# A change to a kernel

A Trainium2 kernel in Tile. Each change is traced through the code before it is run; then its result is given, and at the end why.

## The inputs

From the reference program:

~~~python
D_MODEL = 1024
BATCH = 1
SEQ = 512
DEPTH = 1
N_HEADS = 8
HEAD_DIM = 64
V_DIM = 2 * HEAD_DIM
QK_WIDTH = N_HEADS * 2 * HEAD_DIM
D_ATTN = N_HEADS * V_DIM
Q_BLOCK = 128
ROPE_THETA = 10000.0
D_RNN = D_MODEL
N_RNN_BLOCKS = 8
RNN_BLOCK = D_RNN // N_RNN_BLOCKS
CONV_WIDTH = 4
LRU_C = 8.0
D_FF = 4 * D_MODEL
N_BRANCH = 2
IN_COLS = 2 * D_RNN + 2 * QK_WIDTH + D_ATTN + N_BRANCH * D_MODEL
N_MOD = 6
NORM_EPS = 1e-6
kernel_name = "hybrid_rglru_diffattn_gated_block"
_first_inputs = setup_inputs
~~~

The reference program's inputs, by name, type and shape:

~~~text
x: float32 [1, 512, 1024]
c: float32 [1, 1024]
positions: int32 [1, 512]
w_ada: float32 [1, 1024, 6144]
b_ada: float32 [1, 6144]
w_in: float32 [1, 1024, 7168]
conv_w: float32 [1, 4, 1024]
conv_b: float32 [1, 1024]
rglru_wa: float32 [1, 8, 128, 128]
rglru_ba: float32 [1, 1024]
rglru_wx: float32 [1, 8, 128, 128]
rglru_bx: float32 [1, 1024]
rglru_lambda: float32 [1, 1024]
q_norm_gain: float32 [1, 64]
k_norm_gain: float32 [1, 64]
lambda_q1: float32 [1, 64]
lambda_k1: float32 [1, 64]
lambda_q2: float32 [1, 64]
lambda_k2: float32 [1, 64]
subln_gain: float32 [1, 128]
w_proj_rnn: float32 [1, 1024, 1024]
w_proj_attn: float32 [1, 1024, 1024]
w_out: float32 [1, 1024, 1024]
w_ff1: float32 [1, 1024, 4096]
w_ff2: float32 [1, 4096, 1024]
~~~

## The kernel

This version passes the check below.

~~~python
import math
import numpy as np
import concourse.bass as bass
import concourse.tile as tile
from concourse import mybir
from concourse.masks import make_identity, make_causal_mask
F32 = mybir.dt.float32
F32R = mybir.dt.float32r
BF16 = mybir.dt.bfloat16
I32 = mybir.dt.int32
AF = mybir.ActivationFunctionType
ALU = mybir.AluOpType
AX = mybir.AxisListType
P = 128
S = 512
D = 1024
KC = D // P
TB = S // P
NH = 8
EPS = 1e-6
LAM_INIT = 0.8 - 0.6 * math.exp(-0.3 * 0)
PLAN = ("g0/s0 s1/g1 g2/g3 s2/s3/q1 s4 g4 t1/s5 g5/s6 q2 s7 v1 g6/t2 p0/g7/p1 p2/p3/q3 p4/p5/p6/t3/"
        "p7/m0/m1 m2/m3/m4/m5/m6 m7")
UNITS = [4.25, 5.25, 6.0, 6.75, 5.75, 5.25, 1.75, 5.5]
STEPS = 14
OUT_AT = 2
QT0 = 1
ADA = (2, 4)
HP = 130
TABLES = 4
DV0, DV1 = (0,), (0,)
NWARM, NWARM2 = 2, 1
RSQRT_MAGIC = 0x5F3759DF
V_CW, V_CB, V_BA, V_BX, V_LAM, V_BADA, V_SUB = 0, 32, 40, 48, 56, 64, 112
N_VEC = 113
def build(tc, out, x, xT_in, c, pos, vecs, reps, ada, w_xr, w_xr7, w_qk, w_v, w_gr, w_gm, w_lru,
          w_pr, w_pa, w_out, w_ff1, w_ff2):
    nc = tc.nc
    from contextlib import ExitStack
    with ExitStack() as es:
        const = es.enter_context(tc.tile_pool(name="const", bufs=1))
        wpool = es.enter_context(tc.tile_pool(name="w", bufs=3))
        big = es.enter_context(tc.tile_pool(name="big", bufs=1))
        tmp = es.enter_context(tc.tile_pool(name="tmp", bufs=1))
        psum = es.enter_context(tc.tile_pool(name="ps", bufs=1, space=bass.MemoryType.PSUM))
        mix_es = ExitStack()
        mix = mix_es.enter_context(tc.tile_pool(name="mix", bufs=1))
        B_Q, B_Y, B_M, B_H, B_V, B_T, B_A, B_R = 12, 24, 8, 16, 8, 4, 6, 5
        def slot(tag, bufs, name, dt=F32):
            return (big if tag in "mh" else mix).tile([P, S], dt, name=name, tag=tag, bufs=bufs)
        def t_(name, dt=F32, tag="t"):
            return (tmp if tag == "t" else mix).tile([P, S], dt, name=name, tag=tag,
                                                     bufs=dict(t=B_T, a=B_A, r=B_R)[tag])
        def tiny(name, n, dt=F32):
            return tmp.tile([P, n], dt, name=name, tag=f"s{n}", bufs=4 if n >= 32 else 12)
        def bank(name, tag="mm", bufs=4, dt=F32):
            return psum.tile([P, S], dt, name=name, tag=tag, bufs=bufs)
        def rsqrt(dst, src, n, mul, eps, name):
            eng = nc.vector
            v = tiny(name + "v", n)
            eng.tensor_scalar(v, src, mul, eps, op0=ALU.mult, op1=ALU.add)
            y = tiny(name + "y0", n, I32)
            eng.tensor_scalar(y, v.bitcast(I32), -0.5, float(RSQRT_MAGIC), op0=ALU.mult, op1=ALU.add)
            y = y.bitcast(F32)
            for it in range(3):
                a = tiny(f"{name}a{it}", n)
                eng.tensor_tensor(a, y, y, op=ALU.mult)
                b = tiny(f"{name}b{it}", n)
                y2 = dst if it == 2 else tiny(f"{name}y{it + 1}", n)
                eng.scalar_tensor_tensor(b, a, -0.5, v, op0=ALU.mult, op1=ALU.mult)
                eng.scalar_tensor_tensor(y2, b, 1.5, y, op0=ALU.add, op1=ALU.mult)
                y = y2
        def after(later, earlier):
            tc.add_manual_dep(later.ins, earlier.ins.name,
                              mybir.DependencyInfo(mybir.DependencyClass.NoSync, mybir.DependencyReason.DATA),
                              reason="activation tables")
        def f32(t):
            return t.bitcast(F32)
        n_unit = [0]
        last_wh = [None]
        def load_w(src, n=1024):
            u = n_unit[0]
            n_unit[0] += 1
            w = wpool.tile([P, 1024], F32, name=f"w{u}", tag="w", bufs=3)
            nc.sync.dma_start(w[:, :n], src)
            wh = wpool.tile([P, 1024], F32R, name=f"wh{u}", tag="wh", bufs=2)
            wl = wpool.tile([P, 1024], F32R, name=f"wl{u}", tag="wl", bufs=2)
            with tc.high_priority(HP):
                i_w = nc.scalar.copy(wh[:, :n], w[:, :n])
                nc.vector.tensor_tensor(wl[:, :n], w[:, :n], f32(wh)[:, :n], op=ALU.subtract)
            last_wh[0] = i_w
            return wh, wl
        def mm3(ps, lh, ll, rh, rl, first, last, more=False):
            nc.tensor.matmul(ps, lh, rh, start=first, stop=False, skip_group_check=more)
            nc.tensor.matmul(ps, lh, rl, start=False, stop=False, skip_group_check=more)
            nc.tensor.matmul(ps, ll, rh, start=False, stop=last, skip_group_check=more)
        def project(src, act, name):
            wh, wl = load_w(src)
            ps = bank(name)
            for k in range(KC):
                c0 = slice(k * P, (k + 1) * P)
                mm3(ps, wh[:, c0], wl[:, c0], act[k][0], act[k][1], k == 0, k == KC - 1)
            return ps
        def split_l(dst, src, h):
            return nc.vector.tensor_tensor(dst, src, f32(h), op=ALU.subtract)
        c_sb = [t_(f"c_sb{i}") for i in range(2)]
        for i in range(2):
            nc.sync.dma_start(c_sb[i][0:1, :], c[:, i * S:(i + 1) * S])
        xt = [[slot("y", B_Y, f"x{i}_{j}") for j in range(2)] for i in range(TB)]
        for i in range(TB):
            for j in range(2):
                nc.sync.dma_start(xt[i][j], x[i][:, j * S:(j + 1) * S])
        vec = const.tile([P, N_VEC], F32, name="vec")
        nc.sync.dma_start(vec, vecs)
        ones = const.tile([P, P], F32, name="ones")
        nc.vector.memset(ones, 1.0)
        eps_t = const.tile([P, 1], F32, name="eps_t")
        nc.vector.memset(eps_t, EPS)
        ident = const.tile([P, P], F32, name="ident")
        make_identity(nc, ident)
        mask = const.tile([P, S], BF16, name="mask")
        nc.vector.memset(mask, 0.0)
        make_causal_mask(nc, mask[:, S - P:], 1e30)
        cb = const.tile([P, D], F32, name="cb")
        for i in range(2):
            pc = bank(f"pc{i}")
            nc.tensor.matmul(pc, ones[0:1, :], c_sb[i][0:1, :], start=True, stop=True)
            last_silu = nc.scalar.activation(cb[:, i * S:(i + 1) * S], pc, AF.Silu)
        warm = tiny("warm", 1)
        after(nc.scalar.activation(warm, eps_t, AF.Sqrt), last_silu)
        bada = const.tile([P, 48], F32, name="bada")
        nc.vector.tensor_copy(bada, vec[:, V_BADA:V_BADA + 48])
        for j in (1, 4):
            nc.vector.tensor_scalar(bada[:, j * 8:j * 8 + 8], vec[:, V_BADA + j * 8:V_BADA + j * 8 + 8],
                                    1.0, None, op0=ALU.add)
        mod = const.tile([P, 48], F32, name="mod")
        def ada_chunk(j, k):
            col = j * 8 + k
            w = wpool.tile([P, D], F32, name=f"ada{col}", tag="w", bufs=3)
            nc.sync.dma_start(w, ada[j, k])
            nc.vector.tensor_tensor_reduce(w, w, cb, 1.0, bada[:, col:col + 1], op0=ALU.mult,
                                           op1=ALU.add, accum_out=mod[:, col:col + 1])
        def ada_halves(j, k, prev=None):
            col = j * 8 + k
            start = bada[:, col:col + 1]
            for i in range(2):
                w = slot("q", B_Q, f"ada{col}_{i}")
                cols = slice(i * S, (i + 1) * S)
                nc.sync.dma_start(w, ada[j, k][:, cols])
                end = mod[:, col:col + 1] if i else tiny(f"adah{col}", 1)
                i_ = nc.vector.tensor_tensor_reduce(w, w, cb[:, cols], 1.0, start, op0=ALU.mult,
                                                    op1=ALU.add, accum_out=end)
                start = end
                if prev is not None:
                    after(i_, prev)
        def mcol(j, k):
            return mod[:, j * 8 + k:j * 8 + k + 1]
        ss = const.tile([P, TB], F32, name="ss")
        ssj = const.tile([P, TB, 2], F32, name="ssj")
        for i in range(TB):
            for j in range(2):
                if j == 0:
                    nc.scalar.activation(t_(f"sqx{i}_{j}"), xt[i][j], AF.Square, accum_out=ssj[:, i, j:j + 1])
                else:
                    nc.vector.tensor_tensor_reduce(t_(f"sqx{i}_{j}", tag="a"), xt[i][j], xt[i][j], 1.0, 0.0,
                                                   op0=ALU.mult, op1=ALU.add, accum_out=ssj[:, i, j:j + 1])
        ada_halves(1, 0)
        def warm_pe(i, prev=None):
            m = nc.tensor.matmul(bank(f"warm{i}", "o", 1), ones, xt[TB - 1][1], start=True, stop=True)
            if prev is not None:
                after(m, prev)
        for i in range(NWARM):
            warm_pe(i)
        nc.vector.tensor_tensor(ss, ssj[:, :, 0], ssj[:, :, 1], op=ALU.add)
        rs = const.tile([P, TB], F32, name="rs")
        rv, ry, ra = (tiny(f"rx{i}", TB) for i in range(3))
        nc.vector.tensor_scalar(rv, ss, 1.0 / D, EPS, op0=ALU.mult, op1=ALU.add)
        nc.scalar.activation(ry, ss, AF.Sqrt, bias=eps_t, scale=1.0 / D)
        nc.vector.reciprocal(ry, ry)
        nc.vector.tensor_tensor(ra, ry, ry, op=ALU.mult)
        nc.vector.scalar_tensor_tensor(ra, ra, -0.5, rv, op0=ALU.mult, op1=ALU.mult)
        nc.vector.scalar_tensor_tensor(rs, ra, 1.5, ry, op0=ALU.add, op1=ALU.mult)
        def bcast_cols(src, name, *where):
            dg = t_(name + "d")
            nc.vector.tensor_tensor(dg.rearrange("p (a b) -> p a b", b=P),
                                    ident[:, None, :].to_broadcast([P, TB, P]),
                                    src[:, :, None].to_broadcast([P, TB, P]), op=ALU.mult)
            pb = bank(name, *where)
            nc.tensor.matmul(pb, ones, dg, start=True, stop=True)
            return pb
        def scale_x(j, cols, dve, p_act=None):
            last = None
            for i in range(TB):
                t = xt[i][j][:, cols]
                if i in dve:
                    last = nc.vector.tensor_scalar(t, t, rs[:, i:i + 1], None, op0=ALU.mult)
                else:
                    i_ = nc.scalar.activation(t, t, AF.Copy, scale=rs[:, i:i + 1])
                    if p_act is not None:
                        after(i_, p_act)
            return last
        first_dve = scale_x(0, slice(0, P), (0, 2))
        ada_halves(0, 0, first_dve)
        NK = 7
        xr_ps = [bank(f"xr{n}", *(("mm", 4) if n < 4 else ("sc", 2) if n < 6 else ("o", 1))) for n in range(NK)]
        h = []
        tables_after, split0 = [], []
        def first_chunk(k):
            if k:
                ada_halves(1, k, split0[0])
                ada_halves(0, k)
            w = load_w(w_xr[k], NK * P)
            pt = bank(f"xT{k}", "tp", 1)
            for i in range(TB):
                tr = nc.tensor.transpose(pt[:, i * P:(i + 1) * P], xt[i][k // 4][:, (k % 4) * P:(k % 4 + 1) * P], ident)
            if k == 0:
                for i in range(NWARM2):
                    warm_pe(NWARM + i, tr)
            hh = slot("h", B_H, f"hh{k}", F32R)
            i_ = nc.scalar.activation(hh, pt, AF.Identity, bias=mcol(0, k), scale=mcol(1, k))
            if k:
                after(i_, last_wh[0])
            f = t_(f"hf{k}")
            i_h = nc.scalar.activation(f, pt, AF.Identity, bias=mcol(0, k), scale=mcol(1, k))
            hl = slot("h", B_H, f"hl{k}", F32R)
            i_l = split_l(hl, f, hh)
            tables_after.append(i_h)
            split0.append(i_l)
            h.append((hh, hl))
            if k < 2:
                if k == 0:
                    scale_x(0, slice(P, 2 * P), DV0, i_h)
                scale_x(k, slice(2 * P if k == 0 else 0, S), DV1, i_h)
            return w
        nxt = first_chunk(0)
        rep = mix.tile([P, 6, 64], F32, name="rep", tag="a", bufs=B_A)
        nc.sync.dma_start(rep, reps)
        pos_i = const.tile([P, TB], I32, name="pos_i")
        nc.sync.dma_start(pos_i, pos)
        for k in range(KC):
            wh, wl = nxt
            if k + 1 < KC:
                nxt = first_chunk(k + 1)
            for n in range(NK):
                c0 = slice(n * P, (n + 1) * P)
                mm3(xr_ps[n], wh[:, c0], wl[:, c0], *h[k], k == 0, k == KC - 1)
        def vtiny(name, n=8):
            return const.tile([P, n], F32, name=name)
        lamv = vec[:, V_LAM:V_LAM + 8]
        ab = vtiny("sp_ab")
        after(nc.scalar.activation(ab, lamv, AF.Abs), tables_after[TABLES])
        ex = vtiny("sp_ex")
        nc.scalar.activation(ex, ab, AF.Exp, scale=-1.0)
        den = vtiny("sp_den")
        nc.vector.tensor_scalar(den, ex, 2.0, None, op0=ALU.add)
        nc.vector.reciprocal(den, den)
        sv = vtiny("sp_s")
        nc.vector.tensor_tensor(sv, ex, den, op=ALU.mult)
        sq = vtiny("sp_sq")
        nc.vector.tensor_tensor(sq, sv, sv, op=ALU.mult)
        pl = vtiny("sp_p")
        nc.vector.tensor_scalar(pl, sq, 1.0 / 15, None, op0=ALU.mult)
        for d in (13, 11, 9, 7, 5, 3):
            nc.vector.scalar_tensor_tensor(pl, pl, 1.0 / d, sq, op0=ALU.add, op1=ALU.mult)
        nc.vector.scalar_tensor_tensor(pl, pl, 1.0, sv, op0=ALU.add, op1=ALU.mult)
        mx = vtiny("sp_mx")
        after(nc.vector.tensor_scalar(mx, lamv, -4.0, 0.0, op0=ALU.mult, op1=ALU.max), split0[TABLES])
        sp4 = vtiny("sp4")
        nc.vector.scalar_tensor_tensor(sp4, pl, 8.0, mx, op0=ALU.mult, op1=ALU.add)
        lam2 = const.tile([P, 2], F32, name="lam2")
        for i in range(2):
            lj = t_(f"lj{i}")[:, :64]
            i_ = nc.vector.tensor_tensor_reduce(lj, rep[:, 2 + 2 * i], rep[:, 3 + 2 * i], 1.0, 0.0,
                                                op0=ALU.mult, op1=ALU.add, accum_out=lam2[:, i:i + 1])
            after(i_, split0[TABLES])
        lame = const.tile([P, 2], F32, name="lame")
        nc.scalar.activation(lame, lam2, AF.Exp)
        nlam = const.tile([P, 1], F32, name="nlam")
        nc.vector.tensor_tensor(nlam, lame[:, 1:2], lame[:, 0:1], op=ALU.subtract)
        nc.vector.tensor_scalar(nlam, nlam, -LAM_INIT, None, op0=ALU.add)
        sg = const.tile([P, 1], F32, name="sg")
        i_ = nc.vector.tensor_scalar(sg, vec[:, V_SUB:V_SUB + 1], 1.0 - LAM_INIT, None, op0=ALU.mult)
        inv_freq = (np.float32(10000.0) ** (-np.arange(0, 64, 2, dtype=np.float32) / np.float32(64))).astype(np.float32)
        posf = const.tile([P, TB], F32, name="posf")
        after(nc.vector.tensor_copy(posf, pos_i), split0[TABLES])
        R = [P, TB, 32]
        def rtile(name):
            return mix.tile(R, F32, name=name, tag="a", bufs=B_A)
        fr = rtile("fr")
        for i in range(32):
            nc.gpsimd.memset(fr[:, :, i:i + 1], float(inv_freq[i]))
        ang = rtile("ang")
        nc.vector.tensor_tensor(ang, fr, posf[:, :, None].to_broadcast(R), op=ALU.mult)
        kk = rtile("kk")
        big_c = 12582912.0
        nc.vector.tensor_scalar(kk, ang, 1.0 / (2 * math.pi), big_c, op0=ALU.mult, op1=ALU.add)
        nc.vector.tensor_scalar(kk, kk, -big_c, None, op0=ALU.add)
        rest = 2 * math.pi
        r2 = lambda t: t.rearrange("p a b -> p (a b)")
        for i, bits in enumerate((5, 13, 21, 45)):
            part = round(rest * 2.0 ** bits) / 2.0 ** bits if i < 3 else rest
            rest -= part
            nc.vector.scalar_tensor_tensor(r2(ang), r2(kk), -part, r2(ang), op0=ALU.mult, op1=ALU.add)
        PI = 3.1415925
        nc.vector.tensor_scalar(ang, ang, PI, -PI, op0=ALU.min, op1=ALU.max)
        half_pi = const.tile([P, 1], F32, name="half_pi")
        nc.vector.memset(half_pi, math.pi / 2)
        sn = rtile("sn")
        nc.scalar.activation(sn, ang, AF.Sin)
        nc.scalar.activation(ang, ang, AF.Abs)
        cs = rtile("cs")
        nc.scalar.activation(cs, ang, AF.Sin, bias=half_pi, scale=-1.0)
        ct = const.tile([P, TB, 2, 64], F32, name="ct")
        st = const.tile([P, TB, 2, 64], F32, name="st")
        gq = rtile("gq").rearrange("p a b -> p (a b)").rearrange("p (a b) -> p a b", b=64)
        nc.vector.tensor_scalar(gq[:, 0], rep[:, 0], -0.125, None, op0=ALU.mult)
        nc.vector.tensor_copy(gq[:, 1], rep[:, 1])
        for m in range(2):
            for hf in range(2):
                g_own = gq[:, m, hf * 32:hf * 32 + 32][:, None, :].to_broadcast(R)
                g_oth = gq[:, m, 32 - hf * 32:64 - hf * 32][:, None, :].to_broadcast(R)
                nc.vector.tensor_tensor(ct[:, :, m, hf * 32:hf * 32 + 32], cs, g_own, op=ALU.mult)
                nc.vector.tensor_tensor(st[:, :, m, hf * 32:hf * 32 + 32], sn, g_oth, op=ALU.mult)
            nc.vector.tensor_scalar(st[:, :, m, 0:32], st[:, :, m, 0:32], -1.0, None, op0=ALU.mult)
        sp8 = vtiny("sp8")
        nc.vector.tensor_scalar(sp8, sp4, -2.0, None, op0=ALU.mult)
        def evac_xr(n, ps):
            t = slot("m", B_M, f"xrs{n}")
            nc.scalar.copy(t, ps)
            return t
        def lru_weights():
            wg = []
            for j in range(2):
                w = wpool.tile([P, 1024], F32, name=f"wg{j}", tag="w", bufs=3)
                nc.sync.dma_start(w, w_lru[j])
                halves = []
                for i in range(2):
                    wh = slot("v", B_V, f"wgh{j}_{i}", F32R)
                    wl = slot("v", B_V, f"wgl{j}_{i}", F32R)
                    nc.scalar.copy(wh, w[:, i * S:(i + 1) * S])
                    split_l(wl, w[:, i * S:(i + 1) * S], wh)
                    halves.append((wh, wl))
                wg.append(halves)
            return wg
        vcol = lambda base, n: vec[:, base + n:base + n + 1]
        def conv(n):
            cw = lambda j: vec[:, V_CW + n * 4 + j:V_CW + n * 4 + j + 1]
            xc = slot("y", B_Y, f"xc{n}")
            nc.scalar.activation(xc, xr[n], AF.Identity, bias=vcol(V_CB, n), scale=cw(3))
            for sft in (1, 2, 3):
                nc.vector.scalar_tensor_tensor(xc[:, sft:], xr[n][:, :S - sft], cw(3 - sft), xc[:, sft:],
                                               op0=ALU.mult, op1=ALU.add)
            return xc
        def gates(n, xc, prev):
            xh = t_(f"xch{n}", F32R)
            nc.scalar.copy(xh, xc)
            xl = t_(f"xcl{n}", F32R)
            split_l(xl, xc, xh)
            c0 = slice(n % 4 * P, (n % 4 + 1) * P)
            pg = [bank(f"pg{j}_{n}", "sc", 2) for j in range(2)]
            for j in range(2):
                mm3(pg[j], wg[j][n // 4][0][:, c0], wg[j][n // 4][1][:, c0], xh, xl, True, True)
            r = slot("y", B_Y, f"r{n}")
            after(nc.scalar.activation(r, pg[0], AF.Sigmoid, bias=vcol(V_BA, n)), prev)
            ig = t_(f"ig{n}", tag="a")
            after(nc.scalar.activation(ig, pg[1], AF.Sigmoid, bias=vcol(V_BX, n)), prev)
            nc.vector.tensor_tensor(xc, ig, xc, op=ALU.mult)
            th = slot("m", B_M, f"th{n}")
            last = nc.scalar.activation(th, r, AF.Tanh, scale=sp4[:, n:n + 1])
            return r, xc, th, last
        def lru_sqrt(n, u, th, prev):
            i = nc.scalar.activation(th, th, AF.Sqrt)
            after(i, prev)
            nc.vector.tensor_tensor(u, u, th, op=ALU.mult)
            return i
        def lru_scan(n, a, u, prev):
            after(nc.scalar.activation(a, a, AF.Exp, scale=sp8[:, n:n + 1]), prev)
            nc.vector.scalar_tensor_tensor(u, a, 1.0, u, op0=ALU.add, op1=ALU.mult)
            nc.vector.tensor_tensor_scan(u, a, u, 0.0, op0=ALU.mult, op1=ALU.add)
            return u
        def gelu_block(n):
            ps = project(w_gr[n], h, f"gr{n}")
            g = slot("y", B_Y, f"gel{n}")
            return g, nc.scalar.activation(g, ps, AF.Gelu_apprx_tanh)
        def y_rnn(n, hs, g):
            nc.vector.tensor_tensor(hs, hs, g, op=ALU.mult)
            yh = slot("y", B_Y, f"yh{n}", F32R)
            nc.scalar.copy(yh, hs)
            yl = slot("y", B_Y, f"yl{n}", F32R)
            split_l(yl, hs, yh)
            return yh, yl
        def run(gen):
            while True:
                try:
                    next(gen)
                except StopIteration as e:
                    return e.value
        def token_major(srcs, name):
            pss = [bank(f"{name}{t}") for t in range(TB)]
            for u in range(4):
                wh, wl = load_w(srcs[u])
                for t in range(TB):
                    tc0 = slice(t * P, (t + 1) * P)
                    for k2 in range(2):
                        k = 2 * u + k2
                        c0 = slice(k2 * S, (k2 + 1) * S)
                        mm3(pss[t], h[k][0][:, tc0], h[k][1][:, tc0], wh[:, c0], wl[:, c0],
                            k == 0, k == KC - 1)
                yield
            return pss
        def v_half(hf):
            pss = yield from token_major(w_v[hf], f"v{hf}_")
            vs = []
            for t in range(TB):
                v = slot("v", B_V, f"vs{hf}_{t}")
                nc.scalar.copy(v, pss[t])
                vs.append(v)
            return vs
        def qk_quarter(qt):
            pss = yield from token_major(w_qk[qt], f"qk{qt}_")
            s2 = tiny(f"qs{qt}", 32)
            rot = []
            v4 = lambda t: t.rearrange("p (m g d) -> p m g d", m=2, g=4)
            g8 = lambda t: t.rearrange("p (a b) -> p a b", b=64)
            for t in range(TB):
                raw = t_(f"raw{qt}_{t}", tag="r")
                nc.scalar.copy(raw, pss[t])
                rot.append(raw)
            for t in range(TB):
                raw = rot[t]
                sqt = t_(f"qsq{qt}_{t}", tag="r")
                nc.scalar.activation(sqt, raw, AF.Square)
                nc.vector.tensor_reduce(s2[:, t * 8:t * 8 + 8], g8(sqt), axis=AX.X, op=ALU.add)
                r4, s4 = v4(raw), v4(sqt)
                for hf in range(2):
                    a, b = slice(hf * 32, hf * 32 + 32), slice(32 - hf * 32, 64 - hf * 32)
                    nc.vector.tensor_tensor(s4[:, :, :, a], r4[:, :, :, b],
                                            st[:, t, :, None, a].to_broadcast([P, 2, 4, 32]), op=ALU.mult)
                nc.vector.tensor_tensor(r4, r4, ct[:, t, :, None, :].to_broadcast([P, 2, 4, 64]), op=ALU.mult)
                nc.vector.tensor_tensor(raw, raw, sqt, op=ALU.add)
            rq = tiny(f"rq{qt}", 32)
            rsqrt(rq, s2, 32, 1.0 / 64, EPS, f"rq{qt}")
            for t in range(TB):
                nc.vector.tensor_tensor(g8(rot[t]), g8(rot[t]),
                                        rq[:, t * 8:t * 8 + 8, None].to_broadcast([P, 8, 64]), op=ALU.mult)
            return rot
        def qk_transpose(qt, rot):
            res = []
            half = [slice(0, 64), slice(64, 128)]
            for j in (0, 2, 1, 3):
                pt = bank(f"qT{qt}_{j}", "tp", 1)
                for t in range(TB):
                    nc.tensor.transpose(pt[:, t * P:(t + 1) * P], rot[t][:, j * P:(j + 1) * P], ident)
                th = t_(f"qh{qt}_{j}", F32R)
                nc.scalar.copy(th, pt)
                tl = t_(f"ql{qt}_{j}", F32R)
                split_l(tl, pt, th)
                for m in range(2):
                    if j < 2:
                        st_ = slot("q", B_Q, f"qs{qt}_{j}_{m}", F32R)
                        nc.sync.dma_start(f32(st_)[half[0]], f32(th)[half[m]])
                        nc.sync.dma_start(f32(st_)[half[1]], f32(tl)[half[m]])
                        res.append(st_)
                    else:
                        pair = []
                        for x_, nm_ in ((th, "kh"), (tl, "kl")):
                            st_ = slot("q", B_Q, f"{nm_}{qt}_{j}_{m}", F32R)
                            nc.sync.dma_start(f32(st_)[half[0]], f32(x_)[half[m]])
                            nc.sync.dma_start(f32(st_)[half[1]], f32(x_)[half[m]])
                            pair.append(st_)
                        res.append(pair)
            return [((res[0], res[1]), (res[2], res[3])), ((res[4], res[5]), (res[6], res[7]))]
        def att(name, dt=F32):
            return t_(name, dt, "a")
        def softmax_step(hd, q, k, i, rr):
            n = (i + 1) * P
            nn = max(n, 256)
            qc = slice(i * P, (i + 1) * P)
            sums = tiny(f"sm{hd}_{i}", 2)
            es_ = []
            ps = [bank(f"sc{hd}_{i}_{m}", "sc", 2) for m in range(2)]
            for m in range(2):
                for r in range(2):
                    nc.tensor.matmul(ps[m][:, :nn], q[m][:, qc], k[m][r][:, :nn], start=r == 0, stop=r == 1)
            for m in range(2):
                nm = tiny(f"nm{hd}_{i}_{m}", 1)
                e = att(f"e{hd}_{i}_{m}")
                nc.vector.tensor_tensor_reduce(e[:, :n], ps[m][:, :n], mask[:, S - n:], 1.0, 1e30,
                                               op0=ALU.add, op1=ALU.min, accum_out=nm)
                nc.scalar.activation(e[:, :n], e[:, :n], AF.Exp, bias=nm, scale=-1.0,
                                     accum_out=sums[:, m:m + 1])
                es_.append(e)
            rc = rr[:, 2 * i:2 * i + 2]
            nc.vector.reciprocal(rc, sums)
            cc = tiny(f"cc{hd}_{i}", 1)
            nc.vector.scalar_tensor_tensor(cc, sums[:, 0:1], nlam, rc[:, 1:2], op0=ALU.mult, op1=ALU.mult)
            nc.vector.scalar_tensor_tensor(es_[0][:, :n], es_[1][:, :n], cc, es_[0][:, :n],
                                           op0=ALU.mult, op1=ALU.add)
            return es_[0]
        def weights_t(hd, a, i):
            n = (i + 1) * P
            pt = bank(f"aT{hd}_{i}", "tp", 1)
            for j in range(i + 1):
                nc.tensor.transpose(pt[:, j * P:(j + 1) * P], a[:, j * P:(j + 1) * P], ident)
            aT = att(f"aTs{hd}_{i}")
            if i % 2:
                nc.scalar.copy(aT[:, :n], pt[:, :n])
            else:
                nc.vector.tensor_copy(aT[:, :n], pt[:, :n])
            return aT
        def value_step(aT, i, v, vc, po):
            n = (i + 1) * P
            for j in range(i + 1):
                nc.tensor.matmul(po[:, i * P:n], aT[:, j * P:(j + 1) * P], v[j][:, vc * P:(vc + 1) * P],
                                 start=(j == 0), stop=(j == i))
        def head_norm(hd, po, rr):
            o1 = t_(f"o1{hd}")
            os_ = tiny(f"os{hd}", 4)
            nc.scalar.copy(o1, po)
            osq = t_(f"osq{hd}")
            for t in range(TB):
                nc.scalar.activation(osq[:, t * P:(t + 1) * P], o1[:, t * P:(t + 1) * P], AF.Square,
                                     accum_out=os_[:, t:t + 1])
            r0 = rr[:, 0:8:2]
            o2 = tiny(f"o2{hd}", 4)
            nc.vector.tensor_tensor(o2, r0, r0, op=ALU.mult)
            nc.vector.tensor_tensor(o2, o2, os_, op=ALU.mult)
            orr = tiny(f"or{hd}", 4)
            rsqrt(orr, o2, 4, 1.0 / P, EPS, f"or{hd}")
            nc.vector.tensor_tensor(orr, orr, r0, op=ALU.mult)
            o3 = lambda t: t.rearrange("p (a b) -> p a b", b=P)
            nc.vector.tensor_tensor(o3(o1), o3(o1), orr[:, :, None].to_broadcast([P, TB, P]), op=ALU.mult)
            return o1
        def head_out(hd, o1):
            pt = bank(f"yT{hd}", "tp", 1)
            for t in range(TB):
                nc.tensor.transpose(pt[:, t * P:(t + 1) * P], o1[:, t * P:(t + 1) * P], ident)
            yh = slot("y", B_Y, f"yah{hd}", F32R)
            nc.scalar.activation(yh, pt, AF.Copy, scale=sg)
            yl = slot("y", B_Y, f"yal{hd}", F32R)
            nc.vector.scalar_tensor_tensor(yl, pt, sg, f32(yh), op0=ALU.mult, op1=ALU.subtract)
            return yh, yl
        xr = [evac_xr(n, xr_ps[n]) for n in range(NK)]
        xr.append(evac_xr(NK, project(w_xr7, h, "xr7")))
        wg = lru_weights()
        qk0 = run(qk_quarter(0))
        gel, xcs = [], []
        for n in range(KC):
            gel.append(gelu_block(n))
            xcs.append(conv(n))
        lg = []
        gv = v_half(0)
        for n in range(KC):
            if n % 2 == 0:
                next(gv)
            lg.append(gates(n, xcs[n], gel[-1][1]))
            if n == QT0:
                qk0 = qk_transpose(0, qk0)
        v0 = run(gv)
        sqs = [lru_sqrt(n, lg[n][1], lg[n][2], lg[-1][3]) for n in range(KC)]
        y_att = [None] * NH
        th0, m0, th1 = [], [], []
        qks, vs = {0: qk0}, {0: v0}
        yr = []
        def gate(n, th):
            ps = project(w_gm[n], h, f"gm{n}")
            nc.scalar.activation(th, ps, AF.Tanh, scale=0.5)
            return th
        def gate0(n):
            th0.append(gate(n, slot("m", B_M, f"m0_{n}")))
        def proj_rnn(n):
            pp = project(w_pr[n], yr, f"pr{n}")
            nc.vector.scalar_tensor_tensor(th0[n], th0[n], 1.0, pp, op0=ALU.add, op1=ALU.mult)
            m0.append(th0[n])
        def fill():
            rot = {}
            for group in PLAN.split("/"):
                for op in group.split():
                    o, n = op[0], int(op[1:])
                    if o == "g":
                        gate0(n)
                    elif o == "s":
                        hs = lru_scan(n, lg[n][0], lg[n][1], sqs[-1])
                        yr.append(y_rnn(n, hs, gel[n][0]))
                    elif o == "q":
                        rot[n] = yield from qk_quarter(n)
                    elif o == "t":
                        qks[n] = qk_transpose(n, rot.pop(n))
                    elif o == "v":
                        vs[n] = yield from v_half(n)
                    elif o == "p":
                        proj_rnn(n)
                        ada_chunk(ADA[0], n)
                    elif o == "m":
                        th1.append(gate(KC + n, slot("y", B_Y, f"thg{KC + n}")))
                        ada_chunk(ADA[1], n)
                if o not in "qv":
                    yield
        def heads():
            todo, out_ = [], None
            for hd in range(NH):
                while hd // 2 not in qks or hd // 4 not in vs:
                    yield "need"
                q, k = qks[hd // 2][hd % 2]
                rr = tiny(f"rr{hd}", 8)
                po = None
                for i in range(TB):
                    a = softmax_step(hd, q, k, i, rr)
                    yield hd
                    if i == 0:
                        po = bank(f"po{hd}", "o", 1)
                    if i == OUT_AT and out_ is not None:
                        y_att[hd - 1] = head_out(hd - 1, out_)
                    for d in todo:
                        d()
                        yield hd
                    aT = []
                    todo = [lambda hd=hd, a=a, i=i, aT=aT: aT.append(weights_t(hd, a, i)),
                            lambda i=i, aT=aT, hd=hd, po=po: value_step(aT[0], i, vs[hd // 4], hd % 4, po)]
                for d in todo:
                    d()
                    yield hd
                todo = []
                out_ = head_norm(hd, po, rr)
                yield hd
            y_att[NH - 1] = head_out(NH - 1, out_)
        fl = fill()
        cost = 0.0
        for hd in heads():
            if hd == "need":
                next(fl, None)
                continue
            cost += UNITS[hd] / STEPS
            while cost > 0:
                next(fl, None)
                cost -= 1.0
        for _ in fl:
            pass
        mg = []
        for n in range(KC):
            pp = project(w_pa[n], y_att, f"pa{n}")
            ada_chunk(3, n)
            th = t_(f"mg{n}")
            nc.vector.scalar_tensor_tensor(th, th1[n], 1.0, pp, op0=ALU.add, op1=ALU.mult)
            nc.vector.tensor_tensor(th, th, m0[n], op=ALU.add)
            mh = slot("y", B_Y, f"mh{n}", F32R)
            nc.scalar.copy(mh, th)
            ml = slot("q", B_Q, f"ml{n}", F32R)
            split_l(ml, th, mh)
            mg.append((mh, ml))
        g1h = const.tile([P, 8], F32, name="g1h")
        nc.vector.tensor_scalar(g1h, mod[:, 16:24], 0.5, None, op0=ALU.mult)
        x1, hu = [], []
        acc = t_("acc", tag="a")
        for n in range(KC):
            po = project(w_out[n], mg, f"wo{n}")
            xo = t_(f"xo{n}", tag="r")
            nc.sync.dma_start(xo, xT_in[n])
            t = slot("m", B_M, f"x1_{n}")
            nc.vector.scalar_tensor_tensor(t, po, g1h[:, n:n + 1], xo, op0=ALU.mult, op1=ALU.add)
            x1.append(t)
            if n == 0:
                nc.scalar.activation(acc, t, AF.Square)
            else:
                s = t_(f"sq1_{n}")
                nc.scalar.activation(s, t, AF.Square)
                nc.vector.tensor_tensor(acc, acc, s, op=ALU.add)
            uh = slot("y", B_Y, f"huh{n}", F32R)
            nc.scalar.activation(uh, t, AF.Copy, scale=mcol(4, n))
            ul = slot("y", B_Y, f"hul{n}", F32R)
            nc.vector.scalar_tensor_tensor(ul, t, mcol(4, n), f32(uh), op0=ALU.mult, op1=ALU.subtract)
            hu.append((uh, ul))
        shf = const.tile([P, 8, 2], F32R, name="shf")
        nc.vector.tensor_copy(shf[:, :, 0:1], mod[:, 24:32, None])
        nc.vector.tensor_tensor(shf[:, :, 1:2], mod[:, 24:32, None], f32(shf)[:, :, 0:1], op=ALU.subtract)
        pss = bank("ss2", "tp", 1)
        for t in range(TB):
            nc.tensor.matmul(pss[:, 2 * t:2 * t + 2], acc[:, t * P:(t + 1) * P], ones[:, 0:2], start=True, stop=True)
        rs2 = tiny("rs2", 4)
        rsqrt(rs2, pss[:, 0:2 * TB:2], 4, 1.0 / D, EPS, "r2")
        rb2p = bcast_cols(rs2, "rb2", "sc", 2)
        rb2 = t_("rb2s")
        nc.scalar.copy(rb2, rb2p)
        NU = 2
        early = []
        pcs = bank("shift2w", "o", 1)
        for n in range(NU):
            wh, wl = load_w(w_ff1[0, n])
            ps = bank(f"f1e{n}")
            for k in range(KC):
                c0 = slice(k * P, (k + 1) * P)
                mm3(ps, wh[:, c0], wl[:, c0], hu[k][0], hu[k][1], k == 0, k == KC - 1)
            for k in range(KC):
                c0 = slice(k * P, (k + 1) * P)
                nc.tensor.matmul(pcs[:, 2 * n:2 * n + 2], wh[:, c0], shf[:, k], start=k == 0, stop=False)
                nc.tensor.matmul(pcs[:, 2 * n:2 * n + 2], wl[:, c0], shf[:, k], start=False, stop=k == KC - 1)
            early.append(ps)
        shw = const.tile([P, NU], F32, name="shw")
        nc.vector.tensor_reduce(shw, pcs[:, :2 * NU].rearrange("p (a b) -> p a b", b=2), axis=AX.X, op=ALU.add)
        h2 = []
        for k in range(KC):
            t = t_(f"h2f{k}")
            nc.vector.scalar_tensor_tensor(t, x1[k], mcol(4, k), rb2p, op0=ALU.mult, op1=ALU.mult)
            hh = slot("h", B_H, f"h2h{k}", F32R)
            nc.scalar.activation(hh, t, AF.Identity, bias=mcol(3, k))
            hl = slot("h", B_H, f"h2l{k}", F32R)
            nc.vector.scalar_tensor_tensor(hl, t, mcol(3, k), f32(hh), op0=ALU.add, op1=ALU.subtract)
            h2.append((hh, hl))
        mix_es.close()
        ff = es.enter_context(tc.tile_pool(name="ff", bufs=1))
        C = [[[ff.tile([P, S], F32, name=f"C{r}{c}{t}", tag="c", bufs=8) for t in range(2)]
              for c in range(2)] for r in range(2)]
        H2 = S // 2
        def hidden_relu(qd, n, dst):
            if qd == 0 and n < NU:
                nc.vector.tensor_tensor(dst, early[n], rb2, op=ALU.mult)
                nc.scalar.activation(dst, dst, AF.Relu, bias=shw[:, n:n + 1])
            else:
                ps = project(w_ff1[qd, n], h2, f"f1_{qd}_{n}")
                nc.scalar.activation(dst, ps, AF.Relu)
        def hidden(qd, ahead):
            raw = [ff.tile([P, 4, S], F32, name=f"r2_{qd}_{c}", tag="raw", bufs=2) for c in range(2)]
            for n in range(KC):
                rl = raw[n // 4][:, n % 4, :]
                if n < len(ahead):
                    nc.scalar.activation(rl, ahead[n], AF.Square)
                else:
                    hidden_relu(qd, n, rl)
                    nc.scalar.activation(rl, rl, AF.Square)
            return raw
        def out_product(qd, raw, beside):
            A = [[raw[k][:, :, r * H2:(r + 1) * H2] for k in range(2)] for r in range(2)]
            B = {}
            def get_b(k, c):
                if (k, c) not in B:
                    B[k, c] = []
                    for hf in range(2):
                        b = ff.tile([P, 4, 2 * P], F32, name=f"b{qd}_{k}{c}{hf}", tag="b", bufs=8)
                        k0 = (4 * k + 2 * hf) * P
                        nc.sync.dma_start(b, w_ff2[qd, 4 * c:4 * c + 4, :, k0:k0 + 2 * P].rearrange("n p f -> p n f"))
                        B[k, c].append(b)
                return B[k, c]
            def split_a(src, name, parts=1):
                ah = ff.tile([P, 4, H2], F32R, name=f"{name}h{qd}", tag="ah", bufs=3)
                al = ff.tile([P, 4, H2], F32R, name=f"{name}l{qd}", tag="al", bufs=3)
                for i in range(parts):
                    q = slice(i * 4 // parts, (i + 1) * 4 // parts)
                    nc.scalar.copy(ah[:, q], src[:, q])
                    split_l(al[:, q], src[:, q], ah[:, q])
                return ah, al
            def split_b(b, name, odd):
                v = b.rearrange("p n (k f) -> p k n f", f=P)
                if odd:
                    wh = wpool.tile([P, 1024], F32R, name=f"{name}h", tag="wh", bufs=2)
                    wl = wpool.tile([P, 1024], F32R, name=f"{name}l", tag="wl", bufs=2)
                else:
                    wh = ff.tile([P, 1024], F32R, name=f"{name}h", tag="bh", bufs=2)
                    wl = ff.tile([P, 1024], F32R, name=f"{name}l", tag="bl", bufs=2)
                v4 = lambda t: t.rearrange("p (k n f) -> p k n f", k=2, f=P)
                with tc.high_priority(HP):
                    nc.scalar.copy(v4(wh), v)
                    nc.vector.tensor_tensor(v4(wl), v, f32(v4(wh)), op=ALU.subtract)
                flat = lambda t: t.rearrange("p (k f) -> p k f", k=2)
                return flat(wh), flat(wl)
            seen = set()
            def add_c(r, c, ps, sign):
                for t in range(2):
                    dst = C[r][c][t]
                    if qd == 0 and (r, c, t) not in seen:
                        seen.add((r, c, t))
                        nc.scalar.activation(dst, ps[t], AF.Copy, scale=float(sign))
                    else:
                        nc.vector.tensor_tensor(dst, dst, ps[t], op=ALU.add if sign > 0 else ALU.subtract)
            def product(name, a, bs, ps, first):
                fs = [split_b(b, f"{name}_{qd}_{i}", i) for i, b in enumerate(bs)]
                for hf in range(2):
                    for t in range(2):
                        for kk in range(2):
                            k = 2 * hf + kk
                            ts = slice(t * P, (t + 1) * P)
                            mm3(ps[t], a[0][:, k, ts], a[1][:, k, ts], fs[hf][0][:, kk], fs[hf][1][:, kk],
                                first and k == 0, k == 3, not first)
            def last_product(a, bs):
                fs = [split_b(b, f"pl_{i}", i) for i, b in enumerate(bs)]
                for n in range(4):
                    ps = bank(f"pl{n}")[:, :H2]
                    fc = slice(n * P, (n + 1) * P)
                    for k in range(4):
                        wh, wl = (w[:, k % 2, fc] for w in fs[k // 2])
                        mm3(ps, wh, wl, a[0][:, k], a[1][:, k], k == 0, k == 3)
                    cols = slice(H2, S)
                    nc.vector.scalar_tensor_tensor(x1[n][:, cols], ps, mcol(5, n), x1[n][:, cols],
                                                   op0=ALU.mult, op1=ALU.add)
                    nc.sync.dma_start(out[n][:, cols], x1[n][:, cols])
            def sums(dsts, srcs):
                with tc.high_priority(HP):
                    for d, s_ in zip(dsts, srcs):
                        nc.vector.tensor_tensor(d, d, s_, op=ALU.add)
            X = [bank(f"X{qd}_{t}", "sc", 2) for t in range(2)]
            b11 = get_b(0, 0)
            product("p1", split_a(A[0][0], "a11", 2), b11, X, True)
            sx = ff.tile([P, 4, H2], F32, name=f"sx{qd}", tag="sx", bufs=1)
            with tc.high_priority(HP):
                for i in range(2):
                    q = slice(2 * i, 2 * i + 2)
                    nc.vector.tensor_tensor(sx[:, q], A[1][0][:, q], A[1][1][:, q], op=ALU.subtract)
                s1 = split_a(sx, "s1", 2)
            add_c(0, 0, X, 1)
            def second():
                a12 = split_a(A[0][1], "a12", 2)
                Y = [bank(f"Y{qd}_{t}") for t in range(2)]
                product("p2", a12, get_b(1, 0), Y, True)
                add_c(0, 0, Y, 1)
            if qd == 3:
                second()
            b12 = get_b(0, 1)
            sums(b11, b12)
            Z = [bank(f"Z{qd}_{t}") for t in range(2)]
            product("p5", s1, b11, Z, True)
            beside()
            with tc.high_priority(HP):
                nc.vector.tensor_tensor(sx, sx, A[0][0], op=ALU.subtract)
                s2 = split_a(sx, "s2")
            add_c(1, 1, Z, 1)
            b22 = get_b(1, 1)
            sums(b11, b22)
            product("p6", s2, b11, X, False)
            beside()
            with tc.high_priority(HP):
                nc.vector.tensor_tensor(sx, sx, A[0][1], op=ALU.add)
                s4 = split_a(sx, "s4")
            add_c(0, 1, X, -1)
            product("p3", s4, b22, Z, False)
            nc.vector.tensor_tensor(A[0][0], A[0][0], A[1][0], op=ALU.subtract)
            s3 = split_a(A[0][0], "s3")
            add_c(0, 1, Z, 1)
            sums(b12, b22)
            product("p7", s3, b12, X, False)
            add_c(1, 1, X, -1)
            if qd < 3:
                second()
            a22 = split_a(A[1][1], "a22")
            sums(b11, get_b(1, 0))
            if qd < 3:
                product("p4", a22, b11, X, False)
                add_c(1, 0, X, 1)
                return
            add_c(1, 0, X, 1)
            for n in range(4):
                finish(n, 0, 2)
            for n in range(4):
                finish(n, 2, 4, False)
            for n in range(4, KC):
                finish(n, 0, 4)
            last_product(a22, b11)
        n_fin = [0]
        def finish(n, t0, t1, store=True):
            pt = bank(f"cT{n}_{t0}", *(("tp", 1), ("o", 1))[n_fin[0] % 2])
            n_fin[0] += 1
            for t in range(t0, t1):
                nc.tensor.transpose(pt[:, t * P:(t + 1) * P], C[t // 2][n // 4][t % 2][:, n % 4 * P:(n % 4 + 1) * P],
                                    ident)
            cols = slice(t0 * P, t1 * P)
            nc.vector.scalar_tensor_tensor(x1[n][:, cols], pt[:, cols], mcol(5, n), x1[n][:, cols],
                                           op0=ALU.mult, op1=ALU.add)
            if store:
                nc.sync.dma_start(out[n][:, cols], x1[n][:, cols])
        ahead = []
        for qd in range(4):
            raw = hidden(qd, ahead)
            if qd == 0:
                for n in range(KC):
                    ada_chunk(5, n)
            ahead = []
            def beside():
                if qd < 3:
                    ahead.append(t_(f"ahead{qd + 1}_{len(ahead)}"))
                    hidden_relu(qd + 1, len(ahead) - 1, ahead[-1])
            beside()
            out_product(qd, raw, beside)
def layout(inputs):
    f = {k: np.asarray(v) for k, v in inputs.items()}
    con = np.ascontiguousarray
    def blocks(w):
        kk, nn = w.shape
        return con(w.reshape(kk // P, P, nn // P, P).transpose(2, 1, 0, 3)).reshape(nn // P, P, kk)
    def rows2(w):
        return con(w.reshape(4, 2, P, S).transpose(0, 2, 1, 3)).reshape(4, P, 2 * S)
    w_in = f["w_in"][0]
    xr, gr, q, k, v = (w_in[:, i * D:(i + 1) * D] for i in range(5))
    gm = w_in[:, 5 * D:7 * D]
    feat = lambda a: a.reshape(-1, P).T
    vecs = np.concatenate([
        f["conv_w"][0].reshape(4, KC, P).transpose(2, 1, 0).reshape(P, 32),
        feat(f["conv_b"][0]), feat(f["rglru_ba"][0]), feat(f["rglru_bx"][0]), feat(f["rglru_lambda"][0]),
        feat(f["b_ada"][0]), f["subln_gain"][0][:, None]], axis=1)
    reps = np.stack([f[n][0] for n in ("q_norm_gain", "k_norm_gain", "lambda_q1", "lambda_k1",
                                       "lambda_q2", "lambda_k2")])
    lru = lambda w: w[0].transpose(1, 0, 2).reshape(P, D)
    ff2 = f["w_ff2"][0]
    return {
        "x": con(f["x"].reshape(TB, P, D)),
        "xT_in": con(f["x"][0].T).reshape(KC, P, S),
        "c": con(f["c"]),
        "pos": con(f["positions"].reshape(TB, P).T),
        "vecs": con(vecs),
        "reps": con(np.broadcast_to(reps, (P, 6, 64))),
        "ada": con(f["w_ada"][0].T).reshape(6, KC, P, D),
        "w_xr": con(xr[:, :7 * P]).reshape(KC, P, 7 * P),
        "w_xr7": blocks(xr[:, 7 * P:])[0],
        "w_qk": np.stack([rows2(np.concatenate([q[:, t * 256:t * 256 + 256], k[:, t * 256:t * 256 + 256]], axis=1))
                          for t in range(4)]),
        "w_v": np.stack([rows2(v[:, t * S:(t + 1) * S]) for t in range(2)]),
        "w_gr": blocks(gr),
        "w_gm": blocks(gm),
        "w_lru": np.stack([lru(f["rglru_wa"]), lru(f["rglru_wx"])]),
        "w_pr": blocks(f["w_proj_rnn"][0]),
        "w_pa": blocks(f["w_proj_attn"][0]),
        "w_out": blocks(f["w_out"][0]),
        "w_ff1": blocks(f["w_ff1"][0]).reshape(4, KC, P, D),
        "w_ff2": np.stack([blocks(ff2[t * D:(t + 1) * D]) for t in range(4)]),
    }
def kernel(**inputs):
    import concourse.bacc as bacc
    from concourse.bass_utils import run_bass_kernel_spmd
    nc = bacc.Bacc("TRN2", target_bir_lowering=False, num_devices=1)
    arrays, args = {}, {}
    for name, a in layout(inputs).items():
        arrays[f"in_{name}"] = a
        args[name] = nc.dram_tensor(f"in_{name}", a.shape, mybir.dt.from_np(a.dtype), kind="ExternalInput").ap()
    out = nc.dram_tensor("out_dram", (KC, P, S), F32, kind="ExternalOutput").ap()
    with tile.TileContext(nc) as tc:
        build(tc, out, **args)
    r = run_bass_kernel_spmd(nc, [arrays], core_ids=[0])
    y = np.asarray(r.results[0]["out_dram"])
    return np.ascontiguousarray(y.reshape(D, S).T).reshape(1, S, D)
~~~

## The check

Each version is built for the chip and then run in the instruction-level simulator with its race detector on. The run must end, and the outputs must be finite and agree with the reference within bounds. A version can fail by a data race, a semaphore race, a deadlock, NaN or inf, wrong values, a read of memory that it has not written, or a refusal by the build. The simulator fills memory that was never written with NaN and refuses most reads of bytes that still belong to an earlier tile. Tile gives a tile its slot at its first write; tiles of one tag take their slots in the order in which the code first writes them, while other ready work may be reordered; a deadlock over slots is found when the kernel is built. The race detector takes semaphore waits and drains, with what follows from them, as order. Queue order serves between TensorE's matmuls and transposes, except in the row-tile case below; on another engine it does not order a compute instruction's write after an earlier compute instruction's read, whatever the distance. It also counts as data races, when nothing orders them, two engines on one PSUM bank and 32-partition quadrant, reads included; two matmuls from different row tiles of one tiling mode into one bank and quadrant; and two Pool instructions in which different Q7 cores both read or both write the same 16 partitions, the cores being counted from each operand's start partition. A wait on an engine's compute instruction covers its earlier compute instructions. Most reads of SBUF or PSUM bytes last written under another tensor's name are refused, padding included.

## Change 1, to the kernel above

~~~diff
--- before.py
+++ after.py
@@ -451,9 +451,10 @@
                 pt = bank(f"qT{qt}_{j}", "tp", 1)
                 for t in range(TB):
                     nc.tensor.transpose(pt[:, t * P:(t + 1) * P], rot[t][:, j * P:(j + 1) * P], ident)
-                th = t_(f"qh{qt}_{j}", F32R)
+                tag = "t" if qt else "a"
+                th = t_(f"qh{qt}_{j}", F32R, tag)
                 nc.scalar.copy(th, pt)
-                tl = t_(f"ql{qt}_{j}", F32R)
+                tl = t_(f"ql{qt}_{j}", F32R, tag)
                 split_l(tl, pt, th)
                 for m in range(2):
                     if j < 2:
@@ -543,7 +544,12 @@
         xr = [evac_xr(n, xr_ps[n]) for n in range(NK)]
         xr.append(evac_xr(NK, project(w_xr7, h, "xr7")))
         wg = lru_weights()
-        qk0 = run(qk_quarter(0))
+        qk0 = qk_quarter(0)
+        for n in range(4):
+            next(qk0)
+            for i in range(2):
+                ada_halves(ADA[0], 2 * n + i)
+        qk0 = run(qk0)
         gel, xcs = [], []
         for n in range(KC):
             gel.append(gelu_block(n))
@@ -553,6 +559,9 @@
         for n in range(KC):
             if n % 2 == 0:
                 next(gv)
+            if n < 4:
+                for i in range(2):
+                    ada_halves(ADA[1], 2 * n + i)
             lg.append(gates(n, xcs[n], gel[-1][1]))
             if n == QT0:
                 qk0 = qk_transpose(0, qk0)
@@ -590,10 +599,8 @@
                         vs[n] = yield from v_half(n)
                     elif o == "p":
                         proj_rnn(n)
-                        ada_chunk(ADA[0], n)
                     elif o == "m":
                         th1.append(gate(KC + n, slot("y", B_Y, f"thg{KC + n}")))
-                        ada_chunk(ADA[1], n)
                 if o not in "qv":
                     yield
         def heads():
~~~

### Trace

1. Hunks, in diff order.
- `qk_transpose`: `th` and `tl` take tag "a" (B_A = 6, pool mix) when `qt` is 0, and tag "t" (B_T = 4) otherwise.
- Before the `gelu_block` loop: `qk_quarter(0)` is advanced four times, and each trip calls `ada_halves(2, 2n+i)`. This touches tag "q" (12 slots), tag "s1" (12 slots), `cb`, `bada`, and mod columns 16 to 23.
- In the `gates` loop: for n = 0..3, `ada_halves(4, 2n+i)` is called. It uses the same tags and mod columns 32 to 39.
- In `fill`: the `ada_chunk` calls for ADA[0] and ADA[1] go away. They used tag "w".

2. Are mod columns 16 to 23 and 32 to 39 still all written? With n = 0..3 and i = 0..1, 2n+i runs 0..7, so `col = j * 8 + k` gives 16..23 and 32..39, once each. The first half starts from `bada[:, col:col + 1]` and writes `adah{col}`. The second starts from that and writes `mod[:, col:col + 1]`. The 1.0 added to bada for j = 4 was written long before. The readers, `g1h` and `mcol(4, n)`, come after the heads. The values are the same sum taken in two parts.

3. Does stepping the generator break `run`? `token_major` yields once after each u = 0..3, so four `next` calls stop at the fourth yield. `run(qk0)` then resumes, leaves the loop and returns `rot`. No StopIteration escapes, and all four weight units are issued once.

4. Tag "a" for qt = 0. In code order, ig0 and ig1 come first, then qh0_0, ql0_0, qh0_2 and so on, then ig2. Each ig is read by one `tensor_tensor` and released. Each qh/ql pair is read by the `split_l` and by SBUF-to-SBUF DMAs, which need "q" slots. Six slots hold three pairs. The pairs drain as long as the twelve "q" tiles of qt 0 get slots, which step 6 counts. The shape [P, S] F32R matches that of other users of the tag, so no space grows.

5. Tag "q", first group: the j = 2 calls create 16 tiles `ada16_0` to `ada23_1`. Each is written by one DMA, then read and overwritten by one `tensor_tensor_reduce`, and then released. They wait for nothing later. Their `adah` tiles in "s1" (16 of them over 12 slots) end with the second half's reduce. This group goes through.

6. Tag "q", second group, by hand.
- n = 0: `ada_halves(4, 0)` and `(4, 1)` give four tiles, ada32_0 to ada33_1.
- n = 1: k = 2, 3 give four tiles, ada34_0 to ada35_1. Then `if n == QT0` with QT0 = 1 runs `qk_transpose(0, qk0)`.
- That call makes, for j = 0 and 1, one `st_` per m (4 tiles), and for j = 2 and 3, two per m (8 tiles). The total is 12, exactly B_Q.
- n = 2: `ada_halves(4, 4)` asks for `ada36_0`. All 12 slots hold query and key tiles.
- n = 3: the last four tiles, for columns 38 and 39, follow the same way.
So ada36_0 cannot be written until one of the qt 0 tiles is released.

7. When is the first qt 0 tile released? Heads 0 and 1 read them in `softmax_step`, as `q[m][:, qc]` and `k[m][r][:, :nn]`, for i = 0..3. Head 0's query and key tiles are therefore last read at i = 3, and head 1's are read later still. All of that code stands after the gates loop.

Does waiting for heads 0 and 1 by itself deadlock? Slots are taken at first write and other ready work may overtake, so the ada36_0 DMA alone could be left pending while the heads proceed. In the "q" tag the next tiles are those of `t1`, which in the earlier version already waited for heads 0 and 1. Tag "q" on its own does not close a cycle.

8. What else does that pending reduce hold? Its first half writes `tiny(f"adah{col}", 1)`, and `tiny` uses `tag=f"s{n}"`, hence "s1". The heads use the same tag: `nm = tiny(f"nm{hd}_{i}_{m}", 1)` and `cc = tiny(f"cc{hd}_{i}", 1)`.

Tiles of one tag are first written in code order. adah36 stands before nm0_0_0 in the code, since the gates loop precedes `heads()`. So nm0_0_0 may not be first written before adah36. A free "s1" slot among the 12 does not help, because it is the order that binds.

9. Does head 0 need nm0_0_0 to reach i = 3? Yes. The reduce that evacuates `ps[m]` has `accum_out=nm`, so it is nm's first write. The scores use `bank(f"sc{hd}_{i}_{m}", "sc", 2)`, which has two banks. The banks for i = 1 need those of i = 0, which are released only after that reduce reads them. The matmuls of i = 1, 2 and 3 therefore wait for the nm writes of i = 0, 1 and 2.

The cycle is:
- adah36 is written by the reduce over ada36_0;
- ada36_0 needs a "q" slot of qt 0;
- that slot is freed after head 0 at i = 3, at the earliest;
- head 0 at i = 3 needs nm0_0_0 to have been written;
- nm0_0_0 must follow adah36 in tag "s1".

Every link holds on any schedule.

10. Could a tile of qt 0 be freed without the heads? The only readers of `st_` tiles are the score matmuls. Could a slot of the eight earlier ada tiles be spare? Those take slots before the twelve and are released, leaving 12 in all, and the twelve take every one. Could the second half's reduce, which writes mod, free anything? It needs ada36_1 and adah36, so it comes later still. The cycle stands.

11. Remaining hunk: the removed `ada_chunk` calls took "w" slots and sync DMAs with them. `load_w` still writes and reads its own "w" tiles, and `ada_chunk(3, n)` and `ada_chunk(5, n)` stay. No reader lost its writer.

12. Weighing: the values, the names and the generator stepping are sound. The four `ada_halves` calls at n = 2 and 3 come after the twelve query/key tiles and tie tag "q" to tag "s1" in opposite orders. The forecast is a deadlock over slots, certain on every schedule and found when the kernel is built, before any numeric or race check is reached.

Verdict before the run: it deadlocks (chance of passing: 7 in 100).

### Result

The version deadlocked.

~~~text
DeadlockException: Deadlock detected!
Tile ada36_0_1523 (needed by I-1524, InstDMACopy from kernel.py::149) is waiting for a slot of tag 'q' of pool 'mix' (bufs=12); all of that tag's slots are held by kh0_2_0_1445, kh0_2_1_1451, kh0_3_0_1481, kh0_3_1_1487, kl0_2_0_1448, kl0_2_1_1454, kl0_3_0_1484, kl0_3_1_1490, qs0_0_0_1430, qs0_0_1_1433, qs0_1_0_1466, qs0_1_1_1469.
Tile sc0_1_0_1804 (needed by I-1806, InstMatmult from kernel.py::485) is waiting for a slot of tag 'sc' of pool 'ps' (bufs=2); all of that tag's slots are held by sc0_0_0_1751, sc0_0_1_1752.
Tile raw2_1_2842 (needed by I-2843, InstTensorCopy from kernel.py::427) is waiting for a slot of tag 'r' of pool 'mix' (bufs=5); all of that tag's slots are held by raw1_0_2337, raw1_1_2339, raw1_2_2341, raw1_3_2343, raw2_0_2840.
Tile wh41_3021 (needed by I-3023, InstTensorCopy from kernel.py::89) is waiting for a slot of tag 'wh' of pool 'w' (bufs=2); all of that tag's slots are held by wh39_2916, wh40_2986.
Tile v1_1_2911 (needed by I-2926, InstMatmult from kernel.py::94) is waiting for a slot of tag 'mm' of pool 'ps' (bufs=4); all of that tag's slots are held by qk2_1_2606, qk2_2_2607, qk2_3_2608, v1_0_2910.
Tile w44_3255 (needed by I-3256, InstDMACopy from kernel.py::85) is waiting for a slot of tag 'w' of pool 'w' (bufs=3); all of that tag's slots are held by w41_3019, w42_3082, w43_3142.
If the tiles on a line above must be live at the same time, raise bufs= for their tag or give some of them another tag.
  line 939, in kernel: with tile.TileContext(nc) as tc:
~~~

## Trying a fix

Steps 6 to 9 found it: `ada36_0` waits in tag "q", bufs=12, behind the twelve `qs0`, `kh0` and `kl0` tiles, and `sc0_1_0` waits behind `sc0_0_0` and `sc0_0_1`. A repair must place every ADA[1] half before `qk_transpose(0, qk0)` in the code.

~~~diff
--- before.py
+++ after.py
@@ -560,7 +560,7 @@
             if n % 2 == 0:
                 next(gv)
-            if n < 4:
-                for i in range(2):
-                    ada_halves(ADA[1], 2 * n + i)
+            if n <= QT0:
+                for i in range(4):
+                    ada_halves(ADA[1], 4 * n + i)
             lg.append(gates(n, xcs[n], gel[-1][1]))
             if n == QT0:
~~~

With QT0 = 1, trips 0 and 1 give 4n+i = 0..7, so columns 32 to 39 are still written once each. All 16 tiles now precede the twelve query and key tiles and end with their own reduces, and `adah36` no longer depends on a head. No space is added. The remaining risk is the tag "a" hunk: eight qh/ql tiles stand between ig1 and ig2, but their DMAs now find "q" slots, so they drain. Chance of passing: 90 in 100.

The patched version passed the check.

The run confirms that the build now finds slots and the outputs pass; it was not run on a chip. The patch cures the fault for the check and keeps the change, giving up the spread of ADA[1] over four trips. The cause's "must place every ADA[1] half before" is too strong: giving `adah` a tag of its own in `ada_halves` would, by the code, also open the cycle, though that was not run.

## Why change 1 failed

The deciding rule is the stated one for Tile: a tile gets its slot at its first write, and tiles of one tag are first written in code order, so a free slot in "s1" does not help a later tile. That the "s1" link closes this cycle is read from the code. Before the change, `ada_chunk` protected these lines: it takes only tag "w" and accumulates straight into `mod`, so it touched neither "q" nor "s1".

On a chip. The build stops while the instructions are being ordered, so no program exists and nothing reaches a chip.

The trace in hindsight. Steps 6 to 9 decided it. The message shows the "q" holders and the held score banks; it does not print the "s1" link, which rests on the code. The patched version's pass agrees with it but does not test that link alone.

One false step, 5: "`adah` tiles in "s1" (16 of them over 12 slots)". `ada_halves` makes a `tiny` only for i = 0, so eight calls make 8, over 12 slots. The conclusion that this group goes through is unaffected.

The first result already shows that the build got past the first group, since the twelve query and key tiles hold the slots that it used.

To carry over. When a call is moved, list every tag it takes, small scalar tags included. Where the first write of one of its tiles has to wait for a slot of another tag, check that no later tile of the first tile's tag is needed to free that slot.
